# A change to a kernel

A Trainium2 kernel in raw Bass. Each change is traced through the code before it is run; then its result is given, and at the end why.

## The inputs

From the reference program:

~~~python
D_MODEL = 1024
BATCH = 1
SEQ = 512
DEPTH = 2
N_MIXERS = 2
HEAD_DIM = 64
V_DIM = 2 * HEAD_DIM
N_HEADS = D_MODEL // V_DIM
QK_WIDTH = N_HEADS * 2 * HEAD_DIM
V_WIDTH = N_HEADS * V_DIM
ROT_DIM = HEAD_DIM // 4
ROPE_THETA = 500000.0
Q_BLOCK = 128
CONV_WIDTH = 3
CONV_DIM = D_MODEL
D_FF = 4 * D_MODEL
EPS = 1e-6
N_ATTN = (DEPTH + 1) // 2
N_CONV = DEPTH // 2
N_A_LAYERS = DEPTH // 2
N_B_LAYERS = DEPTH - N_A_LAYERS
DN_ALPHA = (2 * DEPTH) ** 0.25
DN_BETA = (8 * DEPTH) ** -0.25
SSD_EXPAND = 2
SSD_D_INNER = SSD_EXPAND * D_MODEL
SSD_HEAD_DIM = 64
SSD_N_HEADS = SSD_D_INNER // SSD_HEAD_DIM
SSD_N_GROUPS = 8
SSD_HEADS_PER_GROUP = SSD_N_HEADS // SSD_N_GROUPS
SSD_D_STATE = 128
SSD_CONV = 4
SSD_CHUNK = 128
SSD_GN = SSD_N_GROUPS * SSD_D_STATE
SSD_CONV_DIM = SSD_D_INNER + 2 * SSD_GN
SSD_IN_DIM = 2 * SSD_D_INNER + 2 * SSD_GN + SSD_N_HEADS
SSD_DT_MIN = 0.001
SSD_DT_MAX = 0.1
MLA_N_HEADS = D_MODEL // 128
MLA_Q_RANK = 384
MLA_KV_RANK = 256
MLA_NOPE = 128
def setup_inputs(seed=0):
    out = dict(first_inputs(seed))
    for name, value in second_inputs(seed + 1).items():
        if name != "x":
            out[name + "_2"] = value
    return out
def setup_inputs(seed=0):
    import zlib
    import numpy as np
    out = dict(_drawn_inputs(seed))
    spreads = {}
    factors = {'attn_lambda_q2': 8.0,
     'norm_mlp_post': 3.092,
     'ssd_conv_b_2': 8.0,
     'ssd_D_2': 8.0,
     'ssd_norm_g_2': 8.0,
     'kv_norm_g_2': 8.0,
     'kv_up_k_2': 3.083,
     'q_down_proj_2': 2.676,
     'q_norm_g_2': 8.0,
     'q_up_proj_2': 2.731,
     'ffn_conv_b_2': 6.678}
    for name, (base, spread) in spreads.items():
        noise = np.random.default_rng([zlib.crc32(name.encode()), seed]).standard_normal(out[name].shape)
        drawn = base * np.exp(spread * noise) if base else spread * noise
        out[name] = __import__('jax').numpy.asarray(drawn.astype(out[name].dtype))
    for name, factor in factors.items():
        out[name] = (out[name] * factor).astype(out[name].dtype)
    return out
~~~

## The kernel

This version passes the check below. Parts that the changes do not touch are left out, as marked.

~~~python
import math
from contextlib import ExitStack, contextmanager
import numpy as np
import concourse.bass as bass
from concourse import mybir
F32 = mybir.dt.float32
F32R = mybir.dt.float32r
I32 = mybir.dt.int32
ACT = mybir.ActivationFunctionType
ALU = mybir.AluOpType
AX_X = mybir.AxisListType.X
P = 128
T = 512
# ... lines 14 to 43 left out
TRI = {0: (0, 0), 1: (1, 0), 2: (2, 0), 3: (1, 384)}
# ... lines 45 to 73 left out
        self.slot, self.k, self.width, self.source, self.use, self.freed = slot, k, width, source, use, freed
# ... lines 75 to 77 left out
def program(nc, a, out, sections=SECTIONS):
# ... lines 79 to 81 left out
    def sb(name, shape, dt=F32):
# ... lines 83 to 89 left out
    hh = sb("hh", [P, DT_, T], F32R)
    hl = sb("hl", [P, DT_, T], F32R)
    bf_offset = -(-nc.sbuf_base // 32) * 32 + 10 * 4 * T
    bh = sb("bh", [P, 16, T], F32R)
    bf = nc.alloc_sbuf_tensor_at("bf", [P, 5, T], F32, offset=bf_offset)
    bg_offset = -(-nc.sbuf_base // 32) * 32 + 10 * 4 * T
    bl = sb("bl", [P, 16, T], F32R)
# ... lines 97 to 106 left out
    ps = ctx.enter_context(nc.psum_tensor("ps", [P, 8, T], F32))
    ident, ones = con[:, C["ident"]:C["ident"] + P], con[:, C["ones"]:C["ones"] + P]
    rot2 = con[:, C["rot2"]:C["rot2"] + P]
    ident_r, mask_r = cr[:, 0:P], cr[:, P:2 * P]
# ... lines 111 to 123 left out
    class s:
# ... lines 125 to 187 left out
        scores_done = new("scores_done")
# ... lines 189 to 248 left out
        m_scores = new("m_scores")
# ... lines 250 to 254 left out
        m_rot = new("m_rot")
# ... lines 256 to 259 left out
        m_rope = new("m_rope")
# ... lines 261 to 264 left out
        m_r_lo = new("m_r_lo")
# ... lines 266 to 269 left out
        kr_done = new("kr_done")
# ... lines 271 to 379 left out
    def load_slabs(sp, first, end, behind=None):
# ... lines 381 to 420 left out
    def product(pe, po, lh, ll, rh, rl, start, stop):
        pe.matmul(po, lh, rh, start=start, stop=False)
        pe.matmul(po, lh, rl, start=False, stop=False)
        return pe.matmul(po, ll, rh, start=False, stop=stop)
    def multiply(pe, st, pos, i, po, xh, xl, x0, col0=0, m=P, first=True, last=True, signal=True, ready=None,
# ... lines 426 to 429 left out
        for j in range(j0, k):
# ... lines 431 to 433 left out
            end = product(pe, po, wh[:, slot, c:c + m], wl[:, slot, c:c + m], xh[:, x0 + j, :], xl[:, x0 + j, :],
# ... lines 435 to 437 left out
    def multiply_together(pe, st, parts, i, h):
        for pos, _ in parts:
            pe.wait_ge(s.lo_done, st.at(pos, i) + 1)
        for j in range(DT_):
            h.ready(pe, j)
            for pos, po in parts:
                slot, width = slabs[st.at(pos, i)].slot, slabs[st.at(pos, i)].width
                w = slice(j * width, j * width + po.shape[0])
                end = product(pe, po, wh[:, slot, w], wl[:, slot, w], hh[:, j, :], hl[:, j, :], j == 0, j == DT_ - 1)
# ... lines 447 to 455 left out
    class Dense:
# ... lines 457 to 474 left out
        early, rows, ahead, first_work = 0, {}, False, None
        def part(self, pe, n, end):
            self.rows = dict(self.rows)
            j0 = self.rows.get(n, 0)
# ... lines 479 to 481 left out
            for j in range(j0, end):
                w = slice(j * P, (j + 1) * P)
                product(pe, ps[:, self.banks[n], :], wh[:, slab.slot, w], wl[:, slab.slot, w], self.xh[:, j, :],
                        self.xl[:, j, :], j == 0, False)
            self.rows[n] = end
# ... lines 487 to 496 left out
        def together(self, pe):
            for n in range(self.early):
                pe.wait_ge(s.lo_done, self.st.at(n, 0) + 1)
            for j in range(DT_):
                self.ready(pe, j)
                for n in range(self.early):
                    slab = slabs[self.st.at(n, 0)]
                    w = slice(j * P, (j + 1) * P)
                    end = product(pe, ps[:, self.banks[n], :], wh[:, slab.slot, w], wl[:, slab.slot, w],
# ... lines 506 to 509 left out
        def tensor(self, pe):
            st = self.st
            for n, i, t in self.order()[self.early:]:
                if n not in self.rows:
                    pe.wait_ge(s.acc_done, SEED + self.before + self.bank_user(n))
                x0 = 0
                for q in range(self.parts):
                    pos = t * self.parts + q
                    multiply(pe, st, pos, i, ps[:, self.bank_of(n), :], self.xh, self.xl, x0, first=q == 0,
                             last=q == self.parts - 1, ready=self.between(pe, n, x0), j0=self.rows.get(n, 0))
                    x0 += st.slabs[pos][0]
                if self.shift and self.ahead and n == self.early + len(self.rows) // 2:
                    self.shift_sum(pe)
        def between(self, pe, n, x0):
            if n == 0:
                return lambda j: self.ready(pe, x0 + j)
            if self.shift and self.ahead and n == self.early + len(self.rows):
# ... lines 527 to 542 left out
        def shift_sum(self, pe):
            pe.wait_ge(s.gathered, self.f0 + 1)
            for b in range(TB):
                end = pe.matmul(ps[:, self.sum_bank, b:b + 1], gather[:, b * P:(b + 1) * P], ones[:, 0:1],
                                start=b == 0, stop=True, skip_group_check=True)
            end.then_inc(s.cross_stat, 1)
        def shift_spread(self, pe):
            pe.wait_ge(s.cross_var, self.v0["cross_var"] + 1)
            for b in range(TB):
                end = pe.transpose(ps[:, self.sum_bank, b * P:(b + 1) * P], half_mean[:, b:b + 1].to_broadcast([P, P]),
# ... lines 553 to 660 left out
        def evict(self, dve, n, po, cols=slice(0, T)):
            m = acc[:, n, cols]
            if self.shift and n > 1:
                return dve.tensor_tensor(m, m, po, ALU.add)
            if self.kind == "copy":
                return dve.tensor_copy(m, po)
            if self.kind == "add":
                return dve.tensor_tensor(m, m, po, ALU.add)
            return dve.scalar_tensor_tensor(m, xT[:, n, cols], DN_ALPHA, po, ALU.mult, ALU.add)
        def vector(self, dve):
# ... lines 671 to 677 left out
            for j, i, t in self.order():
                wait_product(dve, st, (t + 1) * self.parts - 1, i)
                m, po = tile(acc, j), ps[:, self.bank_of(j), :]
                if self.from_parts:
                    dve.scalar_tensor_tensor(m, tile(hh, j).bitcast(F32), DN_ALPHA, po, ALU.mult,
                                             ALU.add).then_inc(s.half_sum, 1)
                    dve.wait_ge(s.half_sum, j + 1)
                    dve.scalar_tensor_tensor(m, tile(hl, j).bitcast(F32), DN_ALPHA, m, ALU.mult,
                                             ALU.add).then_inc(s.acc_done, 1)
                else:
                    self.evict(dve, j, po).then_inc(s.acc_done, 1)
# ... lines 689 to 701 left out
    class Up:
# ... lines 703 to 711 left out
        def tensor(self, pe):
            for i in loop(pe, self.st.iters, int(self.norm)):
                for t in range(4):
                    pe.wait_ge(s.bank_free, 4 * i + (SEED + self.before + t - 3))
                    multiply(pe, self.st, t, i, ps[:, t, :], hh, hl, 0)
# ... lines 717 to 734 left out
        def vector(self, dve):
            for i in loop(dve, self.st.iters):
                for t in range(4):
# ... lines 738 to 741 left out
                    dve.tensor_tensor(tile(bl, 4 * i + t), tmp[:, 2 + t % 2, :],
# ... lines 743 to 756 left out
    class Reduction:
# ... lines 758 to 760 left out
        def __init__(self, n, width, eps, bank, bank_in=7, squares=None):
# ... lines 762 to 773 left out
        def stat(self, pe, j):
            pe.wait_ge(s.stat_in, self.q0 + j + 1)
            src = tmp[:, 4 + j % 2, :]
            for b in range(TB):
                end = pe.matmul(ps[:, 7, b:b + 1], src[:, b * P:(b + 1) * P], ones[:, 0:1],
                                start=j == 0 and b == 0, stop=j == self.n - 1, skip_group_check=True)
# ... lines 780 to 789 left out
    class Deferred:
# ... lines 791 to 807 left out
        def stat(self, pe):
            pe.wait_ge(s.pre_sum, self.a0 + DT_)
            for b in range(TB):
                end = pe.matmul(ps[:, 7, b:b + 1], gather[:, b * P:(b + 1) * P], ones[:, 0:1],
                                start=b == 0, stop=True, skip_group_check=True)
# ... lines 813 to 835 left out
    class PreNorm:
# ... lines 837 to 844 left out
        def scalar(self, act):
            split.hi(act, 1)
            act.wait_ge(s.vec_in, 16)
            for j in range(DT_):
                x_loaded(act, j)
                act.activation(hh[:, j, :], xT[:, j, :], ACT.Copy, scale=self.g(j)).then_inc(s.h_hi, 1)
# ... lines 851 to 860 left out
        def vector(self, dve):
# ... lines 862 to 865 left out
            for j in range(DT_):
                dve.wait_ge(s.h_hi, self.h + j + 1)
                dve.scalar_tensor_tensor(hl[:, j, :], xT[:, j, :], self.g(j), hh[:, j, :].bitcast(F32), ALU.mult,
# ... lines 869 to 884 left out
        def stat(self, pe):
            pe.wait_ge(s.const_in, 8 * 16)
            pe.wait_ge(s.sq_sum, SEED + self.g0 + DT_ + 1)
            for b in range(TB):
                end = pe.matmul(ps[:, self.BANK, b:b + 1], gather[:, b * P:(b + 1) * P], ones[:, 0:1], start=b == 0,
                                stop=True, skip_group_check=True)
# ... lines 891 to 894 left out
        def spread(self, pe):
            pe.wait_ge(s.cross_rstd, self.v0["cross_rstd"] + 1)
            for b in range(TB):
                end = pe.transpose(ps[:, self.BANK, b * P:(b + 1) * P], rstd4[:, b:b + 1].to_broadcast([P, P]), ident)
# ... lines 899 to 914 left out
    class Crossing:
# ... lines 916 to 937 left out
        def tail_products(self, pe, half):
            d = self.dense
            st, cols = d.st, half_columns(half)
            for n in self.tail:
                i, t = n // d.tiles, n % d.tiles
                po = ps[:, self.bank[half, n], cols]
                self.bank_free(pe, half, n)
                x0 = 0
                for q in range(d.parts):
# ... lines 947 to 949 left out
                    for j in range(slab.k):
                        w = slice(j * slab.width, (j + 1) * slab.width)
                        end = product(pe, po, wh[:, slab.slot, w], wl[:, slab.slot, w], d.xh[:, x0 + j, cols],
# ... lines 953 to 968 left out
        def head_products(self, pe, half):
# ... lines 970 to 975 left out
            for some in (parts[:first], parts[first:]):
                for j in range(DT_ if some else 0):
                    pe.wait_ge(s.h_lo, self.then.h + half * DT_ + j + 1)
                    for k, po in some:
                        slab = slabs[k]
                        w = slice(j * slab.width, j * slab.width + po.shape[0])
                        end = product(pe, po[:, cols], wh[:, slab.slot, w], wl[:, slab.slot, w], hh[:, j, cols],
                                      hl[:, j, cols], j == 0, j == DT_ - 1)
                        if half == 1 and j == DT_ - 1:
                            end.then_inc(s.multiplied, 1)
                    if some[0] is parts[0]:
# ... lines 987 to 1090 left out
        def low(self, eng, half, j):
            cols = half_columns(half)
            eng.wait_ge(s.h_hi, self.then.h + half * DT_ + j + 1)
            eng.tensor_tensor(hl[:, j, cols], self.source(j)[:, cols], hh[:, j, cols].bitcast(F32),
# ... lines 1095 to 1117 left out
    class SquareCrossing(Crossing):
# ... lines 1119 to 1124 left out
        def stat(self, pe, half):
            bank = self.bank[half, DT_ - 1]
            pe.wait_ge(s.sq_sum, self.a0 + self.number(half, DT_ - 1) + 1)
            for b in (2 * half, 2 * half + 1):
                end = pe.matmul(ps[:, bank, half * T // 2 + b:half * T // 2 + b + 1], gather[:, b * P:(b + 1) * P],
                                ones[:, 0:1], start=b == 2 * half, stop=True, skip_group_check=True)
            end.then_inc(s.cross_stat, 1)
        def spread(self, pe, half):
            bank = self.bank[half, DT_ - 1]
            pe.wait_ge(s.cross_rstd, self.r0 + half + 1)
            for b in (2 * half, 2 * half + 1):
                end = pe.transpose(ps[:, bank, b * P:(b + 1) * P], rstd4[:, b:b + 1].to_broadcast([P, P]), ident)
# ... lines 1137 to 1139 left out
        def high(self, act, half, j):
            cols = half_columns(half)
            act.wait_ge(s.x_new, self.x + half * DT_ + j + 1)
            if self.then.gain:
                g = v(self.then.gain, self.then.layer * DT_ + j)
                if half == 0 and j == 0:
                    act.activation(hh[:, j, cols], xT[:, j, cols], ACT.Copy, scale=g).then_inc(s.h_hi, 1)
                    return
                act.activation(hh[:, j, cols], xT[:, j, cols], ACT.Copy, scale=g)
                act.activation(acc[:, j, cols], xT[:, j, cols], ACT.Copy, scale=g).then_inc(s.h_hi, 1)
            else:
                act.activation(hh[:, j, cols], xT[:, j, cols], ACT.Copy).then_inc(s.h_hi, 1)
        def first_value(self, dve):
            pass
        def first_low(self, dve):
# ... lines 1155 to 1159 left out
            dve.scalar_tensor_tensor(hl[:, 0, cols], xT[:, 0, cols], v(self.then.gain, self.then.layer * DT_),
                                     hh[:, 0, cols].bitcast(F32), ALU.mult, ALU.subtract).then_inc(s.h_lo, 1)
# ... lines 1162 to 1183 left out
    class LayerCrossing(Crossing):
# ... lines 1185 to 1214 left out
        def column_sums(self, pe, half, src, to, first, last):
            for b in range(2):
                c = half * T // 2 + b * P
                end = pe.matmul(self.sums(half, to + b), src[:, c:c + P], ones[:, 0:1], start=first and b == 0,
                                stop=last, skip_group_check=True)
# ... lines 1220 to 1226 left out
        def spread_half(self, pe, half, src, to):
            for b in range(2):
                c = 2 * half + b
                end = pe.transpose(to[:, b * P:(b + 1) * P], src[:, c:c + 1].to_broadcast([P, P]), ident)
# ... lines 1231 to 1298 left out
        def high(self, act, half, j):
# ... lines 1300 to 1302 left out
            if self.next:
                act.activation(hh[:, j, cols], acc[:, j, cols], ACT.Identity, bias=b, scale=g).then_inc(s.h_hi, 1)
# ... lines 1305 to 1326 left out
            dve.scalar_tensor_tensor(stat4[:, b], self.sums(half, 2, 2), 1.0 / D, shift_sq[:, b], ALU.mult,
                                     ALU.subtract).then_inc(s.cross_var, 1)
        def first(self, dve, half, j):
            if j == 0:
                dve.wait_ge(s.cross_bc, self.b1 + ((4 if self.next else 7) if half else 1))
            m = acc[:, j, half_columns(half)]
            dve.tensor_tensor(m, m, self.mean(half), ALU.subtract).then_inc(s.shifted, 1)
        def second(self, dve, half, j):
            k = half * self.own + j
            m = acc[:, j, half_columns(half)]
            if j == 0:
                dve.wait_ge(s.cross_bc, self.b1 + (2 * half + 2 if self.next else 4 * half + 3))
            dve.wait_ge(s.shifted, self.c0 + k + 1)
            dve.tensor_tensor(m, m, self.rstd(half), ALU.mult).then_inc(s.normed, 1)
    ORDER = (3, 2, 0, 1)
    SCORED = {3: (1, 2), 2: (5, 6), 0: (5, 6), 1: (8, 8)}
    MAXED = {3: 1, 2: 3, 0: 3, 1: 4}
    SCORE = {(c, 3): (c, 0) for c in range(2)} | {(c, 2): (2 + c, 0) for c in range(2)}
    SCORE |= {(c, 0): (2 + c, 384) for c in range(2)} | {(c, 1): (4, 256 * c) for c in range(2)}
# ... lines 1346 to 1351 stand in the diff
            for b in range(kt, TB):
                end = eng_transpose(ps[:, bank, off + (b - kt) * P:off + (b - kt + 1) * P],
                                    src[:, POFF[b] + kt * P:POFF[b] + (kt + 1) * P], ident)
            if kt != 1:
                end.then_inc(done, 1)
    class DiffAttention:
        V_, Q_, K_, A_ = 8, 9, 10, 11
        lam_exp = ps[:, 2, 0:1]
        cos, sin = cb[:, 0, :], cb[:, 1, :]
        prob = [acc[:, 2:5, :].rearrange("p a t -> p (a t)"), acc[:, 5:8, :].rearrange("p a t -> p (a t)")]
        def __init__(self, st, h):
            self.st, self.h = st, h
        def project(self, pe, h, c, j0=0):
            multiply(pe, self.st, c, h, ps[:, 5 + c, :], hh, hl, 0, j0=j0)
        def rows(self, pe, h, c, j0, j1):
            number = self.st.at(c, h)
            slot = slabs[number].slot
            pe.wait_ge(s.lo_done, number + 1)
            for j in range(j0, j1):
                w = slice(j * P, (j + 1) * P)
                product(pe, ps[:, 5 + c, :], wh[:, slot, w], wl[:, slot, w], hh[:, j, :], hl[:, j, :], j == 0, False)
        def score_products(self, pe, h, b, components=(0, 1)):
            for q, k in ((bh, bh), (bh, bl), (bl, bh)):
# ... lines 1375 to 1407 stand in the diff
        def values(self, pe, h):
            pe.wait_ge(s.at_lo, 3 * h + 3)
            for b in range(TB):
                for kt in range(b + 1):
                    t, off = TRI[kt]
                    w = slice(off + (b - kt) * P, off + (b - kt + 1) * P)
                    k = slice(kt * P, (kt + 1) * P)
                    end = product(pe, ps[:, 4, b * P:(b + 1) * P], bh[:, self.A_ + t, w], bl[:, self.A_ + t, w],
                                  bh[:, self.V_, k], bl[:, self.V_, k], kt == 0, kt == b)
            end.then_inc(s.pv_done, 1)
        def rotate(self, sp, h, c):
            sp.wait_ge(s.raw_done, 3 * h + c + 1)
            if h:
                sp.wait_ge(s.rope_done, 6 * h + 3 * c - 3)
            else:
                sp.wait_ge(s.sq_sum, SEED + self.h.g0 + 1)
            for base in (0, 64):
                for half in range(2):
                    to, src = (slice(base + x * HALF_ROT, base + (x + 1) * HALF_ROT) for x in (half, 1 - half))
# ... lines 1427 to 1438 left out
        def tensor(self, pe):
# ... lines 1440 to 1444 left out
            for c in range(3):
                multiply(pe, self.st, c, 0, ps[:, 5 + c, :], hh, hl, 0,
                         ready=(lambda j: self.h.ready(pe, j), None, norm)[c])
            self.rows(pe, 1, 0, 0, 6)
            self.turn_v(pe, 0)
            pe.wait_ge(s.lam_done, 5)
            def body(h, before):
                ahead = 2 if h == 1 else 0
                self.scores(pe, h, lambda: self.rows(pe, h + 1, 0, ahead, ahead + 1))
# ... lines 1454 to 1461 left out
                else:
# ... lines 1463 to 1468 left out
                    self.rows(pe, 2, 0, 0, 2)
# ... lines 1470 to 1487 left out
        def exps(self, act, h):
            for n, b in enumerate(ORDER):
                act.wait_ge(s.negmax, 4 * h + MAXED[b])
                for c in range(2):
                    bank, off = score_place(h, c, b)
                    w = (b + 1) * P
                    act.activation(self.prob[c][:, POFF[b]:POFF[b] + w], ps[:, bank, off:off + w], ACT.Exp,
# ... lines 1495 to 1510 left out
        def qk_hi(self, act, h):
            act.wait_ge(s.rope_done, 6 * h + 3)
            act.activation(bh[:, self.Q_, :], tmp[:, 0, :], ACT.Copy).then_inc(s.qk_hi, 1)
            act.wait_ge(s.rope_done, 6 * h + 6)
            act.activation(bh[:, self.K_, :], tmp[:, 1, :], ACT.Copy).then_inc(s.qk_hi, 1)
# ... lines 1516 to 1554 left out
        def softmax(self, dve, h):
            for n, b in enumerate(ORDER):
                for c in range(2):
                    bank, off = score_place(h, c, b)
                    dve.wait_ge(s.scores_done, 8 * h + SCORED[b][c])
                    dve.reduce_max(mx[:, 2 * n + c:2 * n + c + 1], ps[:, bank, off:off + (b + 1) * P],
# ... lines 1561 to 1576 left out
        def probs_lo(self, dve, h):
            for b in range(3):
                dve.wait_ge(s.at_hi, 3 * h + b + 1)
                w = slice(0, TRI_W[b])
                dve.tensor_tensor(bl[:, self.A_ + b, w], ps[:, b, w], bh[:, self.A_ + b, w].bitcast(F32),
# ... lines 1582 to 1591 left out
        def out_scaled(self, dve, h):
            dve.wait_ge(s.o_rstd, h + 1)
            dve.tensor_tensor(tmp[:, 5, :].rearrange("p (b e) -> p b e", b=TB),
                              ps[:, 4, :].rearrange("p (b e) -> p b e", b=TB),
                              orstd.rearrange("p (b a) -> p b a", a=1).to_broadcast([P, TB, P]),
                              ALU.mult).then_inc(s.o_norm, 1)
        def qk_lo(self, dve, h):
            dve.wait_ge(s.qk_hi, 2 * h + 1)
            dve.tensor_tensor(bl[:, self.Q_, :], tmp[:, 0, :], bh[:, self.Q_, :].bitcast(F32),
                              ALU.subtract).then_inc(s.qk_lo, 1)
            dve.wait_ge(s.qk_hi, 2 * h + 2)
            dve.tensor_tensor(bl[:, self.K_, :], tmp[:, 1, :], bh[:, self.K_, :].bitcast(F32),
                              ALU.subtract).then_inc(s.qk_lo, 1)
        def v_low(self, dve, h):
            dve.wait_ge(s.v_hi, TB * h + TB)
            for b in range(TB):
                k = slice(b * P, (b + 1) * P)
                dve.scalar_tensor_tensor(bl[:, self.V_, k], ps[:, 7, k], rstd4[:, b:b + 1],
                                         bh[:, self.V_, k].bitcast(F32), ALU.mult, ALU.subtract).then_inc(s.v_lo, 1)
        def out_lo(self, dve, h):
            dve.wait_ge(s.ot_hi, h + 1)
            dve.scalar_tensor_tensor(tile(bl, h), ps[:, 7, :], subg, tile(bh, h).bitcast(F32),
# ... lines 1614 to 1650 left out
    class ShortConv:
# ... lines 1652 to 1656 left out
        def tensor(self, pe):
            def tiles(i, u):
                for n, read in enumerate((s.c_copied, s.conv_u, s.gated)):
                    pe.wait_ge(read, 2 * i + (SEED + u - 1))
                    multiply(pe, self.st, 3 * u + n, i, ps[:, 3 * u + n, :], hh, hl, 0)
            multiply(pe, self.st, 3, 0, ps[:, 3, :], hh, hl, 0)
            self.norm_sum(pe)
            multiply(pe, self.st, 4, 0, ps[:, 4, :], hh, hl, 0)
            self.norm_spread(pe)
            multiply(pe, self.st, 5, 0, ps[:, 5, :], hh, hl, 0)
# ... lines 1667 to 1700 left out
        def norm_sum(self, pe):
            pe.wait_ge(s.stat_used, SEED + self.h.red.s0 + DT_)
            for b in range(TB):
                end = pe.matmul(ps[:, 5, b:b + 1], gather[:, b * P:(b + 1) * P], ones[:, 0:1], start=b == 0, stop=True,
                                skip_group_check=True)
            end.then_inc(s.stat_used, 1)
        def norm_spread(self, pe):
            pe.wait_ge(s.rstd_done, self.h.red.p + 1)
            for b in range(TB):
                end = pe.transpose(ps[:, 7, b * P:(b + 1) * P], rstd4[:, b:b + 1].to_broadcast([P, P]), ident)
            end.then_inc(s.bc_done, 1)
        def vector(self, dve):
# ... lines 1713 to 1715 left out
            for i in loop(dve, 4):
                for u in range(2):
# ... lines 1718 to 1736 left out
                    dve.tensor_tensor(tile(bl, 2 * i + u), t0, tile(bh, 2 * i + u).bitcast(F32),
# ... lines 1738 to 1741 left out
    class GatedUp:
# ... lines 1743 to 1758 left out
        def tensor(self, pe):
            for i in loop(pe, self.st.iters, int(self.fresh)):
                for t in range(4):
                    pe.wait_ge(s.conv_read, 4 * i + (SEED + self.before + t - 3))
                    multiply(pe, self.st, t, i, ps[:, t, :], hh, hl, 0)
# ... lines 1764 to 1777 left out
        def vector(self, dve):
            for i in loop(dve, self.st.iters):
                for u in range(2):
# ... lines 1781 to 1794 left out
                    dve.tensor_tensor(tile(bl, 2 * i + u), value, tile(bh, 2 * i + u).bitcast(F32),
# ... lines 1796 to 1798 left out
    class Latents:
# ... lines 1800 to 1810 left out
        def tensor(self, pe):
            def rows(j):
# ... lines 1813 to 1816 left out
            multiply(pe, self.st, 4, 0, ps[:, 1, :], hh, hl, 0, ready=rows)
# ... lines 1818 to 1822 left out
            for j in range(DT_):
                w = slice(j * P, (j + 1) * P)
                end = product(pe, ps[:, 2, :], wh[:, slab.slot, w], wl[:, slab.slot, w], hh[:, j, :], hl[:, j, :],
# ... lines 1826 to 1831 left out
        def spread(self, pe):
            pe.wait_ge(s.cross_rstd, self.v0["cross_rstd"] + 1)
            for b in range(TB):
                end = pe.transpose(ps[:, 6, b * P:(b + 1) * P], rstd4[:, b:b + 1].to_broadcast([P, P]), ident)
            end.then_inc(s.cross_bc, 1)
        def query_sums(self, pe):
            pe.wait_ge(s.cross_var, self.v0["cross_var"] + 1)
            pe.wait_ge(s.stat_used, SEED + self.q.s0 + 2)
            for b in range(TB):
                end = pe.matmul(ps[:, 7, b:b + 1], tmp[:, 4, b * P:(b + 1) * P], ones[:, 0:1], start=b == 0, stop=True,
                                skip_group_check=True)
# ... lines 1843 to 1849 left out
        def q_high(self, act, j):
            act.activation(hh[:, j, :], ps[:, self.Q_BANK[j], :], ACT.Copy, scale=v("q_g", j)).then_inc(s.kvq_hi, 1)
        def scalar(self, act):
# ... lines 1853 to 1874 left out
            for e in range(2):
                rows = slice(64 * e, 64 * e + 64)
                act.activation(hh[rows, 5 + e, :], acc[rows, 2, :], ACT.Copy).then_inc(s.kvq_hi, 1)
            act.wait_ge(s.kvq_lo, 5)
            self.q.square(act, 2, ps[:, self.Q_BANK[2], :], 5)
            for e in range(2):
                other = slice(64 - 64 * e, 128 - 64 * e)
                act.activation(hh[other, 5 + e, :], acc[other, 2, :], ACT.Copy, scale=0.0).then_inc(s.kr_done, 1)
                act.activation(hl[other, 5 + e, :], acc[other, 2, :], ACT.Copy, scale=0.0).then_inc(s.kr_done, 1)
        def q_low(self, dve, n, j):
            dve.wait_ge(s.kvq_hi, n)
            dve.scalar_tensor_tensor(hl[:, j, :], ps[:, self.Q_BANK[j], :], v("q_g", j), hh[:, j, :].bitcast(F32),
# ... lines 1887 to 1908 left out
        def vector(self, dve):
# ... lines 1910 to 1924 left out
            for j in range(2):
                dve.wait_ge(s.kvq_hi, 3 + j)
                dve.tensor_tensor(bl[:, self.KV + j, :], acc[:, j, :], bh[:, self.KV + j, :].bitcast(F32),
# ... lines 1928 to 1933 left out
            for e in range(2):
                rows = slice(64 * e, 64 * e + 64)
                dve.wait_ge(s.kvq_hi, 6 + e)
                dve.tensor_tensor(hl[rows, 5 + e, :], acc[rows, 2, :], hh[rows, 5 + e, :].bitcast(F32),
# ... lines 1938 to 1957 left out
    class LatentAttention:
        QN, QR, KN, A_ = 8, 9, 10, 12
        V_ = (11, 15)
        WHERE = {3: (0, 0), 2: (1, 0), 0: (1, 384), 1: (2, 0)}
        SCORED = {3: 1, 2: 3, 0: 3, 1: 4}
        V_BANK = (7, 4)
# ... lines 1964 to 1979 left out
        def project_nope(self, pe, h):
            multiply(pe, *self.weights("nope", h), ps[:, 5, :], hh, hl, 0)
        def project_key(self, pe, h):
            multiply(pe, *self.weights("key", h), ps[:, 6, :], bh, bl, Latents.KV)
        def project_rope(self, pe, p):
            if p:
                pe.wait_ge(s.m_v_lo, 4 * p)
            multiply(pe, *self.weights("rope", p), ps[:, self.rope_bank(p), :], hh, hl, 0)
        def project_value(self, pe, p):
            if p:
                pe.wait_ge(s.m_rope, 3 * p + 1)
            number = self.number("value", p)
            slab = slabs[number]
            slot, k, width = slab.slot, slab.k, slab.width
            pe.wait_ge(s.lo_done, number + 1)
            for b in range(TB):
                tok = slice(b * P, (b + 1) * P)
                po = ps[:, self.V_BANK[b // 2], b % 2 * width:(b % 2 + 1) * width]
                for j in range(k):
                    w = slice(j * width, (j + 1) * width)
                    end = product(pe, po, bh[:, Latents.KV + j, tok], bl[:, Latents.KV + j, tok], wh[:, slot, w], wl[:, slot, w],
# ... lines 2001 to 2018 stand in the diff
        def values(self, pe, h):
            pe.wait_ge(s.m_v_lo, 4 * (h // 2) + 4)
            pe.wait_ge(s.m_out_lo, h + SEED)
            for kt in range(TB):
                t, off = TRI[kt]
                w, k = slice(off, off + (TB - kt) * P), slice(kt * P, (kt + 1) * P)
                v = self.V_[h % 2]
                end = product(pe, ps[:, 3, kt * P:T], bh[:, v, k], bl[:, v, k],
                              bh[:, self.A_ + t, w], bl[:, self.A_ + t, w], kt == 0, kt == TB - 1)
            end.then_inc(s.m_pv, 1)
        def turn(self, pe, p):
            pe.wait_ge(s.m_raw, p + 1)
            pe.matmul(ps[:, self.rope_bank(p), :], rot2, tmp[:, 0, :], start=True, stop=True).then_inc(s.m_rot, 1)
        def tensor(self, pe):
            pe.wait_ge(s.kvq_lo, 4)
            self.project_key(pe, 0)
            pe.wait_ge(s.kvq_lo, 5)
            pe.wait_ge(s.kr_done, 1)
            self.project_rope(pe, 0)
            self.lat.query_sums(pe)
            multiply(pe, *self.weights("nope", 0), ps[:, 5, :], hh, hl, 0,
# ... lines 2040 to 2045 left out
            def fill(rows):
                for _ in range(rows):
# ... lines 2048 to 2074 left out
        def exps(self, act, h):
            for n, b in enumerate((3, 2, 0, 1)):
                act.wait_ge(s.m_negmax, 4 * h + MAXED[b])
                bank, off = self.WHERE[b]
                w = (b + 1) * P
                act.activation(self.prob[:, POFF[b]:POFF[b] + w], ps[:, bank, off:off + w], ACT.Exp,
                               bias=nm[:, n:n + 1], scale=Latents.q_scale[:, b:b + 1],
                               accum_out=den[:, n:n + 1]).then_inc(s.m_exp, 1)
        def raw(self, act, p):
            wait_product(act, *self.weights("rope", p))
            if p:
                act.wait_ge(s.m_r_lo, p)
            act.activation(tmp[:, 0, :], ps[:, self.rope_bank(p), :], ACT.Copy).then_inc(s.m_raw, 1)
        def nope_hi(self, act, h):
            wait_product(act, *self.weights("nope", h))
            act.activation(bh[:, self.QN, :], ps[:, 5, :], ACT.Copy).then_inc(s.m_hi, 1)
        def k_hi(self, act, h):
            wait_product(act, *self.weights("key", h))
            act.activation(bh[:, self.KN, :], ps[:, 6, :], ACT.Copy).then_inc(s.m_hi, 1)
# ... lines 2094 to 2097 left out
        def rope_hi(self, act, p):
            act.wait_ge(s.m_rope, 3 * p + 3)
            act.activation(bh[:, self.QR, :], tmp[:, 0, :], ACT.Copy).then_inc(s.m_r_hi, 1)
        def value_views(self):
            for n, bank in enumerate(self.V_BANK):
                for e in range(2):
                    src = ps[:, bank, :].rearrange("p (b e c) -> p b e c", b=2, e=2)[:, :, e, :]
                    to = [x[:, self.V_[e], n * 256:(n + 1) * 256].rearrange("p (b c) -> p b c", b=2) for x in (bh, bl)]
# ... lines 2106 to 2139 left out
        def softmax(self, dve, h):
            for n, b in enumerate((3, 2, 0, 1)):
                bank, off = self.WHERE[b]
                dve.wait_ge(s.m_scores, 4 * h + self.SCORED[b])
                dve.reduce_max(mx[:, n:n + 1], ps[:, bank, off:off + (b + 1) * P], axis=AX_X).then_inc(s.m_max, 1)
# ... lines 2145 to 2154 left out
        def low(self, dve, h, n, t, src):
            dve.wait_ge(s.m_hi, 2 * h + n + 1)
            dve.tensor_tensor(bl[:, t, :], src, bh[:, t, :].bitcast(F32), ALU.subtract).then_inc(s.m_lo, 1)
# ... lines 2158 to 2167 left out
        def rope_low(self, dve, p):
            dve.wait_ge(s.m_r_hi, p + 1)
            dve.tensor_tensor(bl[:, self.QR, :], tmp[:, 0, :], bh[:, self.QR, :].bitcast(F32),
                              ALU.subtract).then_inc(s.m_r_lo, 1)
        def probs_lo(self, dve, h):
            for b in range(3):
                dve.wait_ge(s.m_at_hi, 3 * h + b + 1)
                w = slice(0, TRI_W[b])
                dve.tensor_tensor(bl[:, self.A_ + b, w], ps[:, b, w], bh[:, self.A_ + b, w].bitcast(F32),
                                  ALU.subtract).then_inc(s.m_at_lo, 1)
        def out_lo(self, dve, h):
            dve.wait_ge(s.m_out_hi, h + 1)
            dve.tensor_tensor(tile(bl, h), ps[:, 3, :], tile(bh, h).bitcast(F32), ALU.subtract).then_inc(s.m_out_lo, 1)
        def vector(self, dve):
            self.low(dve, 0, 0, self.KN, ps[:, 6, :])
            self.lat.query_variance(dve)
            self.rope(dve, 0)
            self.low(dve, 0, 1, self.QN, ps[:, 5, :])
            self.rope_low(dve, 0)
            self.lat.query_scale(dve)
            for h in range(HEADS):
# ... lines 2189 to 2196 left out
                if more:
                    self.low(dve, h + 1, 0, self.QN, ps[:, 5, :])
                if h % 2 and more:
                    self.rope_low(dve, h // 2 + 1)
                if more:
                    self.low(dve, h + 1, 1, self.KN, ps[:, 6, :])
# ... lines 2203 to 2210 left out
    class StepSizes:
# ... lines 2212 to 2231 left out
        def turn(self, pe):
            pe.wait_ge(s.cum_done, 4)
            for r in range(TB):
                row, off = TRI[r]
                end = pe.transpose(ps[:, 5, r * SSD_H:(r + 1) * SSD_H], xT[0:SSD_H, row, off:off + P],
# ... lines 2237 to 2271 left out
        def running(self, dve):
# ... lines 2273 to 2277 left out
            for r in range(TB):
                row, off = TRI[r]
                dve.tensor_tensor_scan(xT[0:SSD_H, row, off:off + T - r * P], one[:, r * P:T], e[:, r * P:T],
# ... lines 2281 to 2291 left out
    class Ssd:
# ... lines 2293 to 2304 left out
        def rows(self, pe, i, pos, end):
# ... lines 2306 to 2309 left out
            for j in range(end):
                w = slice(j * P, (j + 1) * P)
                product(pe, ps[:, self.bank_of(i, pos), :], wh[:, slot, w], wl[:, slot, w], hh[:, j, :], hl[:, j, :],
                        j == 0, False)
        def project(self, pe, i, pos, ready=None, j0=0):
# ... lines 2315 to 2323 left out
            multiply(pe, self.st, pos, i - self.i0, ps[:, self.bank_of(i, pos), :], hh, hl, 0, ready=ready,
                     j0=j0)
        def cb_products(self, pe, i):
# ... lines 2327 to 2329 left out
            for r in (0, 1, 3, 2):
                row, off = TRI[r]
                k = slice(r * P, (r + 1) * P)
                end = product(pe, ps[:, 3 + row, off:off + T - r * P], bh[:, self.B_, k], bl[:, self.B_, k],
                              bh[:, self.C_, r * P:T], bl[:, self.C_, r * P:T], True, True)
                if r != 1:
                    end.then_inc(s.cb_done, 1)
        def spread_sums(self, sp, j, pair):
            for k in (2 * pair, 2 * pair + 1):
# ... lines 2339 to 2343 left out
                sp.dma_start(self.decay[k].rearrange("p a t -> p (a t)")[:, 0:RUN_W],
                             running[h:h + 1, :].to_broadcast([P, RUN_W])).then_inc(s.decay_in[pair], 16)
        def outputs(self, pe, i, p):
# ... lines 2347 to 2349 left out
            for r in range(TB):
                row, off = TRI[r]
                for h in range(2):
                    c = (r % 2) * 256 + (2 * p + h) * PD
                    end = pe.matmul(ps[h * PD:(h + 1) * PD, 6, r * P:T], self.x_turned[:, r // 2, c:c + PD],
                                    self.decay[2 * p + h][:, row, off:off + T - r * P], start=r == 0, stop=r == TB - 1)
            end.then_inc(s.y_done, 1)
        def group_sums(self, pe, i):
            pe.wait_ge(s.y_stat, 2 * (i + self.g0) + (SEED + 1))
            for b in range(TB):
                end = pe.matmul(ps[:, 7, b:b + 1], tmp[:, 5, b * P:(b + 1) * P], ones[:, 0:1],
                                start=b == 0, stop=True, skip_group_check=True)
            end.then_inc(s.y_stat, 1)
        def group_spread(self, pe, i):
            pe.wait_ge(s.y_rstd, i + self.g0 + 1)
            for b in range(TB):
                end = pe.transpose(ps[:, 7, b * P:(b + 1) * P], orstd[:, b:b + 1].to_broadcast([P, P]), ident)
# ... lines 2367 to 2377 left out
        def tensor(self, pe):
# ... lines 2379 to 2382 left out
            def body(i, group, ahead, norm=False):
# ... lines 2384 to 2393 left out
                for k in range(HPG):
# ... lines 2395 to 2397 left out
                    if start and k == 1:
                        self.rows(pe, 1, 3, 2)
# ... lines 2400 to 2408 left out
                if ahead:
                    if start:
                        self.rows(pe, 1, 5, 2)
# ... lines 2412 to 2475 left out
        def head_exps(self, act, j, k):
# ... lines 2477 to 2479 left out
            for r in range(TB):
                row, off = TRI[r]
                c = HPG * j + r * SSD_H + k
                e = self.decay[k][:, row, off:off + T - r * P]
# ... lines 2484 to 2574 left out
        def mask_sums(self, eng, j, pair):
            eng.wait_ge(s.decay_in[pair], 32 * (j + 1))
            for k in (2 * pair, 2 * pair + 1):
                flat = self.decay[k].rearrange("p a t -> p (a t)")
                for blocks in (self.decay[k][:, 0:2, 0:P], flat[:, 896:1152].rearrange("p (a t) -> p a t", a=2)):
                    eng.tensor_tensor(blocks, blocks, causal, ALU.add).then_inc(s.e_arg, 1)
        def weights(self, dve, i, k):
# ... lines 2582 to 2585 left out
            for r in range(TB):
                row, off = TRI[r]
                c = HPG * j + r * SSD_H + k
                e = self.decay[k][:, row, off:off + T - r * P]
                dve.scalar_tensor_tensor(e, e, dt_nat[:, c:c + 1], ps[:, 3 + row, off:off + T - r * P],
# ... lines 2591 to 2606 left out
        def bc_low(self, dve, i, n):
            dve.wait_ge(s.bc_hi, 2 * (i + self.g0) + n + 1)
            dve.tensor_tensor(bl[:, self.B_ + n, :], tmp[:, 1 + n, :], bh[:, self.B_ + n, :].bitcast(F32),
# ... lines 2610 to 2640 left out
        def y_low(self, dve, i):
            j = i + self.g0
            for p in range(2):
                dve.wait_ge(s.y_hi, 2 * j + p + 1)
                dve.tensor_tensor(tile(bl, 2 * i + p), self.y[p], tile(bh, 2 * i + p).bitcast(F32),
# ... lines 2646 to 2729 left out
    class Start:
        def __init__(self, norm):
            self.norm = norm
        def sync(self, sp):
# ... lines 2734 to 2748 left out
            for n, x in enumerate(("attn_lambda_q1", "attn_lambda_k1", "attn_lambda_q2", "attn_lambda_k2")):
                sp.dma_start(acc[:, 1, 64 * n:64 * n + 64], a[x].to_broadcast([P, 64])).then_inc(s.const_in, 16)
            sp.dma_start(vec[:, gains:NV], a["vecs"][:, gains:NV]).then_inc(s.const_in, 16)
        def late(self, sp):
            sp.wait_ge(s.const_in, 8 * 16)
            sp.dma_start(positions[:], a["positions_2"].to_broadcast([P, T])).then_inc(s.const_in, 16)
        def vector(self, dve):
# ... lines 2756 to 2759 left out
            dve.tensor_copy(ident_r, ident).then_inc(s.const_r, 1)
            dve.tensor_copy(mask_r, acc[:, 0:2, :].rearrange("p a t -> p (a t)")[:, 0:P])\
# ... lines 2762 to 2799 left out
    for n, section in enumerate(sections):
# ... lines 2801 to 2808 left out
        if section == "attention":
# ... lines 2810 to 2812 left out
            d = att.out = add(Dense(st_o, bh, bl, 1, att.ready, "copy", "squares", tail=2))
# ... lines 2814 to 2816 left out
        elif section == "conv":
            hid = hidden_before[0]
            crossing.next = add(ShortConv(st_conv, h))
            d = add(Dense(st_cout, bh, bl, 1, hidden_ready(hid), "copy", "squares", tail=2))
            crossing = add(SquareCrossing("mix_post", 1, d, next_input))
            x, h = crossing.done, crossing.then
        elif section.startswith("mlp"):
            layer = int(section[-1])
            norm = h
            for half in range(2):
# ... lines 2827 to 2832 left out
                d = add(Dense(down, bh, bl, 2, hidden_ready(hid), *kind))
            crossing = add(SquareCrossing("mlp_post", layer, d, next_input, factor=norm))
            x, h = crossing.done, crossing.then
        elif section.startswith("ffn"):
            layer = int(section[-1])
            for half in range(2):
# ... lines 2839 to 2844 left out
                d = add(Dense(down, bh, bl, 2, hidden_ready(hid), *kind))
# ... lines 2846 to 2848 left out
        elif section == "mla":
            crossing.next = add(Latents(st_lat, h))
            lat = add(LatentAttention(st_mla, crossing.next))
            d = lat.out = add(Dense(st_mo, bh, bl, 1, lat.ready, "residual", "sums", tail=2))
# ... lines 2853 to 2855 left out
        elif section == "ssd":
            sizes = add(StepSizes(st_dt, st_ssd[0][0]))
            crossing.next = sizes
            for half in range(2):
                ssd = add(Ssd(st_ssd[half][0], half, sizes, d))
                kind = ("residual", None, True) if half == 0 else ("add", "sums", False, 2)
                d = ssd.out = add(Dense(st_ssd[half][1], bh, bl, 1, ssd.ready, *kind))
# ... lines 2863 to 2911 left out
def packed_vectors(x):
    at, n = vector_columns()
    rows = np.zeros((n, P), np.float32)
    def put(name, arr):
        arr = np.ascontiguousarray(arr).reshape(-1)
        k = -(-arr.size // P)
        rows[at[name]:at[name] + k].reshape(-1)[:arr.size] = arr
# ... lines 2919 to 2982 left out
~~~

## The check

Each version is built for the chip and then run in the instruction-level simulator with its race detector on. The run must end, and the outputs must be finite and agree with the reference within bounds. A version can fail by a data race, a semaphore race, a deadlock, NaN or inf, wrong values, a read of memory that it has not written, or a refusal by the build. The simulator fills memory that was never written with NaN and refuses most reads of bytes that still belong to an earlier tile.

## Change 1, to the kernel above

~~~diff
--- before.py
+++ after.py
@@ -1346,6 +1346,13 @@
     def score_place(h, c, b):
         return (6, 0) if (c, b) == (1, 1) and 0 < h < HEADS - 1 else SCORE[c, b]
     POFF = {0: 0, 1: 128, 2: 384, 3: 768}
+    def mask_bank(pe, po):
+        if po.shape[-1] == P and len(po.shape) == 2:
+            moving = mask_r
+        else:
+            moving = mask_r.rearrange("p (a t) -> p a t", a=1).to_broadcast([P, 2, P])
+            po = po if len(po.shape) == 3 else po.rearrange("p (a t) -> p a t", a=2)
+        pe.matmul(po, ident_r, moving, start=True, stop=False, skip_group_check=True)
     def attended(eng_transpose, src, done):
         for kt in (0, 1, 3, 2):
             bank, off = TRI[kt]
@@ -1375,33 +1382,35 @@
                 for c in components:
                     bank, off = score_place(h, c, b)
                     rows = slice(64 * c, 64 * c + 64)
-                    pe.matmul(ps[:, bank, off:off + (b + 1) * P], q[rows, self.Q_, b * P:(b + 1) * P],
-                              k[rows, self.K_, 0:(b + 1) * P], start=q is bh and k is bh, stop=False,
-                              skip_group_check=True)
-        def score_masks(self, pe, h, blocks):
-            for c, b in blocks:
-                bank, off = score_place(h, c, b)
-                pe.matmul(ps[:, bank, off + b * P:off + (b + 1) * P], ident_r, mask_r, start=False, stop=True,
-                          skip_group_check=True).then_inc(s.scores_done, 1)
+                    end = pe.matmul(ps[:, bank, off:off + (b + 1) * P], q[rows, self.Q_, b * P:(b + 1) * P],
+                                    k[rows, self.K_, 0:(b + 1) * P], start=False, stop=q is bl,
+                                    skip_group_check=True)
+                    if q is bl:
+                        end.then_inc(s.scores_done, 1)
+        def masks(self, pe):
+            for c in range(2):
+                mask_bank(pe, ps[:, c, 3 * P:T])
+            for c in range(2):
+                mask_bank(pe, ps[:, 2 + c, 2 * P:T])
         def scores(self, pe, h, beside):
+            self.masks(pe)
             pe.wait_ge(s.qk_lo, 2 * h + 2)
-            for b in (3, 2):
+            for b in (3, 2, 0):
                 self.score_products(pe, h, b)
-            self.score_masks(pe, h, ((0, 3), (1, 3), (0, 2), (1, 2)))
-            self.score_products(pe, h, 0)
-            self.score_masks(pe, h, ((0, 0), (1, 0)))
             if h > 0:
                 beside()
                 pe.wait_ge(s.o_norm, h)
             if 0 < h < HEADS - 1:
+                for c in range(2):
+                    bank, off = score_place(h, c, 1)
+                    mask_bank(pe, ps[:, bank, off + P:off + 2 * P])
                 self.score_products(pe, h, 1)
-                self.score_masks(pe, h, ((0, 1), (1, 1)))
             else:
+                mask_bank(pe, ps[:, 4, :].rearrange("p (c k) -> p c k", c=2)[:, :, P:2 * P])
                 for c in range(2):
                     if c:
                         pe.wait_ge(s.scores_done, 8 * h + 7)
                     self.score_products(pe, h, 1, (c,))
-                    self.score_masks(pe, h, ((c, 1),))
         def probs_turned(self, pe, h):
             pe.wait_ge(s.combined, 4 * h + 4)
             attended(pe.transpose, self.prob[0], s.at_done)
@@ -2001,18 +2010,24 @@
                                   j == 0, j == k - 1)
             end.then_inc(s.multiplied, 1)
         def scores(self, pe, h):
+            if h == 0:
+                pe.wait_ge(s.m_r_lo, 1)
+            mask_bank(pe, ps[:, 0, 3 * P:T])
+            mask_bank(pe, ps[:, 1, 2 * P:T])
+            mask_bank(pe, ps[:, 2, P:2 * P])
             pe.wait_ge(s.m_lo, 2 * h + 2)
             pe.wait_ge(s.m_r_lo, h // 2 + 1)
             for b in (3, 2, 0, 1):
                 bank, off = self.WHERE[b]
                 n = (b + 1) * P
                 q, po = slice(b * P, n), ps[:, bank, off:off + n]
-                product(pe, po, bh[:, self.QN, q], bl[:, self.QN, q], bh[:, self.KN, 0:n], bl[:, self.KN, 0:n],
-                        True, False)
-                pe.matmul(ps[:, bank, off + n - P:off + n], ident_r, mask_r, start=False, stop=False)
                 kr = 5 + h % 2
-                product(pe, po, bh[:, self.QR, q], bl[:, self.QR, q], hh[:, kr, 0:n], hl[:, kr, 0:n],
-                        False, True).then_inc(s.m_scores, 1)
+                for left, right, t in ((bh, bh, self.KN), (bh, bl, self.KN), (bl, bh, self.KN),
+                                       (bh, hh, kr), (bh, hl, kr), (bl, hh, kr)):
+                    row = self.QN if t == self.KN else self.QR
+                    end = pe.matmul(po, left[:, row, q], right[:, t, 0:n], start=False, stop=left is bl and t == kr,
+                                    skip_group_check=True)
+                end.then_inc(s.m_scores, 1)
         def probs_turned(self, pe, h):
             pe.wait_ge(s.m_combined, 4 * h + 4)
             attended(pe.transpose, self.prob, s.m_at)
~~~

### Trace

1. Hunks in order.
 - `mask_bank` is new. It is a PE matmul of `ident_r` by `mask_r` into 128 or 2×128 PSUM columns, `start=True, stop=False`.
 - `score_products` becomes `start=False`, `stop=q is bl`, and increments `scores_done`. `score_masks` goes.
 - `masks` is new, for banks 0 to 3, and is called before the wait on `qk_lo`. The b=1 masks go to banks 4 and 6.
 - The `LatentAttention.scores` masks go to banks 0, 1 and 2 first, with an extra `m_r_lo` wait at h = 0. Two `product` calls become six matmuls with `start=False`.

2. Shapes of `mask_bank`. `ps[:, c, 3 * P:T]` is [128,128], so `moving = mask_r`. `ps[:, 2 + c, 2 * P:T]` is [128,256], so it is split with a=2 and the mask is repeated over a zero-step middle dim, N = 256. `ps[:, 4, :]...[:, :, P:2 * P]` is already [128,2,128], columns 128–255 and 384–511. Each output stays in one bank, at most 512 columns. `ident_r` and `mask_r` are slices of `cr`, the same operands that the removed mask matmuls used. Identity times mask gives the mask. The shapes agree.

3. Does every column then get the right accumulate or overwrite? The Trainium skill's PSUM page says `first_mm` clears the bits of the whole bank on the quadrants written, and that a later matmul adds where the bit is set and overwrites where it is clear.
 - Bank 0, b=3: the mask sets 384–511. The first `bh, bh` product overwrites 0–383 and adds on 384–511. The next two add everywhere.
 - Bank 2, c=0: the mask sets 256–511. b=2 covers 0–383, overwriting 0–255 and adding on 256–383. b=0 covers 384–511, all on the mask. Each diagonal block gets exactly one mask.
 - Bank 4 at h = 0 or the last head: bits are set on 128–255 and 384–511. c=0 uses 0–255 and c=1 uses 256–511, and neither clears the other.
 - All outputs span 128 partitions, so the per-quadrant bit rule causes no stale quadrant. Only one `start=True` of `scores` falls in each bank per head. The values hold.

4. Middle heads: `score_place` gives (4, 0) and (6, 0). The masks go to columns 128–255 of both, and the products then cover 0–255. `beside()` writes bank 5 through `rows(pe, h + 1, 0, ...)`, so the bank 6 clear does not damage an open projection there. The old first product also cleared bank 6 with `start=True`, at the same point after `pe.wait_ge(s.o_norm, h)`.

5. Counts of `scores_done`. In `score_products` the c loop is innermost, so the last pass (`bl, bh`) increments c=0 then c=1. b=3 gives 1, 2; b=2 gives 3, 4; b=0 gives 5, 6; b=1 gives 7, 8. `SCORED` has 3:(1,2), 2 and 0:(5,6), 1:(8,8). At 5 both blocks of bank 2 are finished and at 6 those of bank 3. The in-loop `8 * h + 7` is met by c=0 of b=1, before c=1. No count is lost: 8 per head as before. Matmuls complete in program order by the TensorE page, so an increment on the last product covers the earlier ones.

6. Row tiles. Components use rows 0–63 and 64–127, and the PSUM page warns that different row tiles must not write one bank at once. Interleaved components use banks 0/1, 2/3 and 4/6. Bank 4 alone serves both, on the first and last heads, and `pe.wait_ge(s.scores_done, 8 * h + 7)` separates them. A full-array mask stands before a 64-row product in one bank. Can they overlap? The mask uses every row group, including the product's, so the two are not separate row tiles running side by side.

7. Early masks for h > 0, now ahead of `qk_lo`. Who last reads banks 0–3? Banks 0–2 hold the turned probabilities of h−1, read by `probs_lo`, itself after `at_hi`. `values` starts with `pe.wait_ge(s.at_lo, 3 * h + 3)`. Bank 3 holds the scores of c=1, read before the combination; `probs_turned` waits for `combined, 4 * h + 4`. Must both lie before `scores(h)` on PE? The wait `o_norm, h` inside `scores(h)` needs `out_scaled(h-1)`, which needs bank 4 from `values(h-1)`. In between lie the masks, the products of b = 3, 2, 0 and `beside`, which is `rows` in the middle heads, and none of them is `values(h-1)`. So PE has already passed those waits and the banks are free.

8. Early masks for h = 0. The line before the body is `pe.wait_ge(s.lam_done, 5)`, which fits `lam_exp = ps[:, 2, 0:1]`. Another possible tenant is `PreNorm.BANK`, whose number and readers are left out. It cannot sensibly be 5, 6 or 7, where the projections accumulate. Bank 4 would be safe, since its mask follows `qk_lo`; a bank in 0–3 read late would race. The printed lines do not show such a read. This stays the open risk.

9. Who orders `mask_r` before the first early read? It is written by `dve.tensor_copy(mask_r, ...)` in `Start.vector`, at the head of the DVE work. The old first read followed `qk_lo`, a DVE count. The new one follows `lam_done`, whose increments are left out. No printed line shows it unordered, but the closing line is unseen.

10. MLA, h = 0: `pe.wait_ge(s.m_r_lo, 1)`. In `vector`, DVE runs low KN, query_variance, rope, low QN, then `rope_low`. So `m_r_lo` 1 comes after `m_lo` 2 in DVE's strict FIFO, and this wait is as strong as the old pair for banks 0–2, whatever `rope_bank(0)` is.

11. MLA, h > 0: masks write banks 0–2 before `m_lo` 2h+2. The last readers are the high and low copies of the turned probabilities. `values` reads `bl[:, self.A_ + t, w]`, written by `probs_lo` after its PSUM reads; its printed waits are `m_v_lo` and `m_out_lo`, so a wait on `m_at_lo` must stand in the omitted lines of `tensor`. If it does, and stands ahead of `scores(h)`, the banks are free. Later rope banks: `project_rope` waits `m_v_lo, 4 * p` and `project_value` waits `m_rope`, which points to the `V_BANK` pair (7, 4), outside 0–2.

12. MLA arithmetic. The six triples are QN·KN in three forms, then QR·`hh`/`hl` at `kr` in three forms. `t == self.KN` is 10 while kr is 5 or 6, so the row choice is right. `stop` and the increment fall on the sixth. Bank 1 gets masks on 256–511 for b=2 and b=0, and bank 2 on 128–255 for b=1. `SCORED` {3:1, 2:3, 0:3, 1:4} matches order 3, 2, 0, 1. Masking first leaves unmasked entries starting from the mask's zero, so they are unchanged.

13. Weighing: arithmetic, bits, counts and row tiles close. The riskiest new access is the bank 0–3 mask before `qk_lo`, closed for h > 0 by `pe.wait_ge(s.at_lo, 3 * h + 3)` and for the lambda bank by `pe.wait_ge(s.lam_done, 5)`. A race at h = 0 through an unseen bank user is the chief alternative. The forecast is a pass.

Verdict before the run: it passes the check (chance of passing: 70 in 100).

### Result

The version passed the check. It also gave the right result on a Trainium2 chip.

## Why change 1 passed

A near version failed with a data race:

~~~text
PsumBankConflict: PSUM bank conflict (core 0): PE WRITE(ps) and the earlier DVE READ(ps) both use PSUM bank 0, partitions 0-31, and nothing orders them: the earlier instruction is DVE instruction #1586 and engine PE is only synchronized with DVE instructions through #1585.
Prior Instruction I-9097 : DVE TensorTensor wait:S[m_rot]>=1 out=[dt.float32@tmp_set+512:[[3072, 128], [1, 512]]] in=[dt.float32@ps_set:[[4096, 128], [1, 512]], dt.float32@acc_set+3584:[[4096, 128], [1, 512]]] op=AluOpType.mult  update:S[m_rope]++1
[cut]
~~~

From that version to this one:

~~~diff
--- before.py
+++ after.py
@@ -2011,4 +2011,6 @@
             end.then_inc(s.multiplied, 1)
         def scores(self, pe, h):
+            if h == 0:
+                pe.wait_ge(s.m_r_lo, 1)
             mask_bank(pe, ps[:, 0, 3 * P:T])
             mask_bank(pe, ps[:, 1, 2 * P:T])
~~~

The place that could most easily break is the MLA mask at h = 0. `mask_bank(pe, ps[:, 0, 3 * P:T])` now stands before the wait on `m_lo`, and without a wait ahead of it its `start=True` matmul could write PSUM bank 0 while a rope step still reads that bank.

The near version lacks only `if h == 0:` / `pe.wait_ge(s.m_r_lo, 1)`. Its message names DVE instruction #1586, a `TensorTensor` waiting on `S[m_rot]>=1`, reading `ps` bank 0 and incrementing `m_rope`, against a PE write. PE was synchronized only through #1585. The message as shown does not name the writing instruction, but in the near version the first mask is the only write into bank 0 between the place of the added wait and the waits on `m_lo` and `m_r_lo`.

With the added wait, PE passes only after `rope_low(dve, 0)`. In `vector`, `self.rope(dve, 0)` precedes it on the DVE queue, and `rope_low` waits for `m_r_hi`, which `rope_hi` raises after `act.wait_ge(s.m_rope, 3 * p + 3)`. So the bank 0 read is complete. Before the change, `pe.wait_ge(s.m_lo, 2 * h + 2)` and `pe.wait_ge(s.m_r_lo, h // 2 + 1)` stood ahead of the first score product, and at h = 0 each follows `self.rope(dve, 0)` on the DVE queue.

The deciding rule is in the message and the Trainium skill's PSUM page: two engines must not use one bank and quadrant at once, whatever the columns. The chip run gave the right result for this version; no chip run of the near version is shown.

The trace in hindsight. The forecast was right. Step 10 decided it: `m_r_lo` 1 follows `rope_low`, so the wait covers banks 0–2 "whatever `rope_bank(0)` is". Step 13 nevertheless ranked the attention masks before `qk_lo` as riskiest; the near run puts the hazard in MLA at h = 0.

Step 11 speaks of h > 0 only, and no printed line contradicts it; the rope read of bank 0 in the message is the one at h = 0, which step 10 covers. That later rope banks lie outside 0–2 stays an inference, since the `rope_bank` line is left out.

Steps 8, 9 and 11 rested on left-out lines: `PreNorm.BANK`, the `lam_done` increments and the `m_at_lo` wait. The pass shows no fault there in the simulator.

To carry over. When a PSUM-initialising matmul is moved ahead of a wait, find every earlier reader of that bank that the wait was covering, other uses of the bank such as the rotated product included, and check that a wait before the new write still covers it.
